# A change to a kernel

A Trainium2 kernel in raw Bass. Each change is traced through the code before it is run; then its result is given, and at the end why.

## The inputs

From the reference program:

~~~python
D_MODEL = 1024
BATCH = 1
SEQ = 256
DEPTH = 2
DEC_BATCH = 1
DEC_SEQ = 256
PAST_LEN = 128
GRID_W = 64
Q_BLOCK = 128
HEAD_DIM = 64
EPS = 1e-6
A_HEADS = 8
A_KV_HEADS = 2
A_GROUP = A_HEADS // A_KV_HEADS
A_WIDTH = A_HEADS * HEAD_DIM
A_KV_WIDTH = A_KV_HEADS * HEAD_DIM
ROT_FREQS = HEAD_DIM // 4
ROPE_THETA = 10000.0
B_HEADS = 4
B_V_DIM = 2 * HEAD_DIM
B_QK_WIDTH = B_HEADS * 2 * HEAD_DIM
B_WIDTH = B_HEADS * B_V_DIM
N_BRANCHES = 2
IN_COLS = A_WIDTH + 2 * A_KV_WIDTH + 2 * B_QK_WIDTH + B_WIDTH + N_BRANCHES * D_MODEL
REL_BUCKETS = 32
REL_MAX_DIST = 128
N_EXPERTS = 16
N_GROUPS = 4
EXPERTS_PER_GROUP = N_EXPERTS // N_GROUPS
TOP_K = 2
D_FF_EXPERT = 512
kernel_name = 'hybrid_gqa_diffattn_grouped_moe_encoder'
_drawn_inputs = setup_inputs
def setup_inputs(seed: int = 0) -> dict:
    key = jax.random.key(seed)
    ks = jax.random.split(key, 32)
    f32 = jnp.float32
    def nrm(k, shape, scale):
        return jax.random.normal(k, shape, f32) * scale
    return {
        'x_prompt': nrm(ks[0], (BATCH, SEQ, D_MODEL), 1.0),
        'x_sample': nrm(ks[1], (DEC_BATCH, DEC_SEQ, D_MODEL), 1.0),
        'c_prompt': nrm(ks[2], (BATCH, D_MODEL), 1.0),
        'c_sample': nrm(ks[3], (DEC_BATCH, D_MODEL), 1.0),
        'w_ada': nrm(ks[4], (DEPTH, D_MODEL, 6 * D_MODEL), 0.5 * D_MODEL ** -0.5),
        'b_ada': nrm(ks[5], (DEPTH, 6 * D_MODEL), 0.02),
        'norm_attn': 1.0 + nrm(ks[6], (DEPTH, D_MODEL), 0.02),
        'norm_ffn': 1.0 + nrm(ks[7], (DEPTH, D_MODEL), 0.02),
        'w_in': nrm(ks[8], (DEPTH, D_MODEL, IN_COLS), D_MODEL ** -0.5),
        'q_norm_a': 1.0 + nrm(ks[9], (DEPTH, HEAD_DIM), 0.02),
        'k_norm_a': 1.0 + nrm(ks[10], (DEPTH, HEAD_DIM), 0.02),
        'lambda_q1': nrm(ks[11], (DEPTH, HEAD_DIM), 0.1),
        'lambda_k1': nrm(ks[12], (DEPTH, HEAD_DIM), 0.1),
        'lambda_q2': nrm(ks[13], (DEPTH, HEAD_DIM), 0.1),
        'lambda_k2': nrm(ks[14], (DEPTH, HEAD_DIM), 0.1),
        'subln_b': 1.0 + nrm(ks[15], (DEPTH, B_V_DIM), 0.02),
        'rel_bias': nrm(ks[16], (REL_BUCKETS, B_HEADS), 0.5),
        'w_branch_a': nrm(ks[17], (DEPTH, A_WIDTH, D_MODEL), A_WIDTH ** -0.5),
        'w_branch_b': nrm(ks[18], (DEPTH, B_WIDTH, D_MODEL), B_WIDTH ** -0.5),
        'w_out': nrm(ks[19], (DEPTH, D_MODEL, D_MODEL), D_MODEL ** -0.5),
        'w_router': nrm(ks[20], (D_MODEL, N_EXPERTS), D_MODEL ** -0.5),
        'router_bias': nrm(ks[21], (N_EXPERTS,), 0.01),
        'w_gate': nrm(ks[22], (DEPTH, N_EXPERTS, D_MODEL, D_FF_EXPERT), D_MODEL ** -0.5),
        'w_up': nrm(ks[23], (DEPTH, N_EXPERTS, D_MODEL, D_FF_EXPERT), D_MODEL ** -0.5),
        'w_down': nrm(ks[24], (DEPTH, N_EXPERTS, D_FF_EXPERT, D_MODEL), D_FF_EXPERT ** -0.5),
        'final_norm': 1.0 + nrm(ks[25], (D_MODEL,), 0.02),
    }
def setup_inputs(seed=0):
    import zlib
    import numpy as np
    out = dict(_drawn_inputs(seed))
    spreads = {}
    factors = {'norm_attn': 3.598,
     'q_norm_a': 8.0,
     'k_norm_a': 5.418,
     'lambda_q1': 3.363,
     'lambda_k1': 3.605,
     'lambda_q2': 3.302,
     'lambda_k2': 3.561,
     'subln_b': 3.761,
     'final_norm': 2.797}
    for name, (base, spread) in spreads.items():
        noise = np.random.default_rng([zlib.crc32(name.encode()), seed]).standard_normal(out[name].shape)
        drawn = base * np.exp(spread * noise) if base else spread * noise
        out[name] = __import__('jax').numpy.asarray(drawn.astype(out[name].dtype))
    for name, factor in factors.items():
        out[name] = (out[name] * factor).astype(out[name].dtype)
    return out
~~~

## The kernel

This version passes the check below. Parts that the changes do not touch are left out, as marked.

~~~python
import math
from contextlib import ExitStack
import numpy as np
import concourse.bass as bass
from concourse import mybir
F32 = mybir.dt.float32
F32R = mybir.dt.float32r
I32 = mybir.dt.int32
ALU = mybir.AluOpType
ACT = mybir.ActivationFunctionType
AX = mybir.AxisListType.X
P = 128
D = 1024
KC = D // P
SEQ = 256
GROUPS = 2
TOK = SEQ * GROUPS
TT = TOK // P
DEPTH = 2
HD = 64
# ... lines 21 to 26 left out
NE = 16
# ... lines 28 to 34 left out
MAX_TILES = 2 * TOK // P + NE
TILE_ROWS = MAX_TILES * P
BUCKETS = 32
BIG = 1e30
CONST_COLS = {}
_at = 0
# ... lines 41 to 47 stand in the diff
KEPT_W = CONST_COLS["bucket"][0]
RING = 6
ADA = MC * P // 512
# ... lines 51 to 63 left out
PARTS_BEFORE = 16
# ... lines 65 to 90 left out
def constants():
# ... lines 92 to 109 left out
    axis = np.where((i % HD) // 32 == 0, 0, 1)
# ... lines 111 to 118 left out
    bucket = np.where(rel > 0, 16, 0) + np.where(n < 8, n, np.minimum(large, 15))
# ... lines 120 to 134 left out
PERIODS = len(PAIRS)
# ... lines 136 to 263 left out
def build_trunk(nc, t_in, y_prompt, y_sample):
    layer_uses_of = [psum_uses(layer_uses(layer)) for layer in range(DEPTH)]
    layer_count = layer_uses_of[DEPTH - 1][1]
# ... lines 267 to 269 left out
    with ctx:
        def sb(name, shape, dt=F32):
            return ctx.enter_context(nc.sbuf_tensor(name, shape, dt))
        def sem(name):
# ... lines 274 to 279 stand in the diff
            hT = under.enter_context(nc.sbuf_tensor("hT", [P, KC, TOK], F32))
        w_lo = [sb(f"w_lo{s}", [P, 4096], F32R) for s in range(4)]
        w_hi = sb("w_hi", [P, W_BUFS, KC, P], F32R)
        x_hi = sb("x_hi", [P, KC, TOK], F32R)
        x_lo = sb("x_lo", [P, KC, TOK], F32R)
        xT = sb("xT", [P, KC, TOK])
        bias = sb("bias", [P, B_HEADS, 2, SEQ])
        rel_rows = bias[:, :, :, :].rearrange("p h t s -> p h (t s)")
        const = sb("const", [P, KEPT_W])
        with ExitStack() as under:
            zone = under.enter_context(nc.sbuf_tensor("zone", [P, 13 * 1024], F32))
# ... lines 291 to 293 left out
        def part(at, n):
            return z[:, at:at + n]
# ... lines 296 to 311 left out
        o_hi = {"ga": [part_r(11264 + 512 * c, TOK) for c in range(4)],
                "gb": [part_r((8192, 8704, 10240, 10752)[c], TOK) for c in range(4)]}
        o_lo = {"ga": [part_r(512 * c, TOK) for c in range(4)], "gb": [part_r(2048 + 512 * c, TOK) for c in range(4)]}
# ... lines 315 to 317 left out
        xg_lo = part_r(8192, 2048).rearrange("p (b c n) -> p b c n", b=2, c=KC)
        y_row = part(10240, 2048).rearrange("p (b d) -> p b d", b=2)
        aT_hi = part_r(12288, 512).rearrange("p (f n) -> p f n", f=FC)
# ... lines 321 to 326 stand in the diff
        relb = part(9216, 4)
        relb_wide = part(9220, 512).rearrange("p (h q) -> p h q", h=B_HEADS)
        bucket = part(9732, 512)
        x_square = part(12288, 1024)
        x_diag = part(11264, TOK).rearrange("p (t n) -> p t n", t=TT)
        x_rms = part(11776, 2 * TT).rearrange("p (i t) -> p i t", i=2)
        gate_rows = ring[1][:, 0:GROUPS * D].rearrange("p (g d) -> p g d", g=GROUPS)
        norm_row = ring[1][:, GROUPS * D:(GROUPS + 1) * D]
        gate_diag = ring[2][:, 0:GROUPS * D].rearrange("p (g c n) -> p g c n", g=GROUPS, c=KC)
        x_squares = ring[2][:, GROUPS * D:(GROUPS + 1) * D]
        with ExitStack() as under:
            tmp = under.enter_context(nc.sbuf_tensor("tmp", [P, 2, TOK], F32))
        br_hi = sb("br_hi", [P, 2, 4, P], F32R)
        root = sb("root", [P, 2, TOK])
        squares = root[:, :, SEQ:TOK]
        silu = tmp
        act_rows = root[:, 0, :]
        rstd = sb("rstd", [P, TOK])
# ... lines 345 to 362 left out
        ob_rms = sb("ob_rms", [P, 2, 2 * PERIODS])
# ... lines 364 to 368 left out
        logits = part(12288, TOK)
        tok_root2 = part(12800, TT)
        tok_rstd2 = part(12808, TT)
        spread_diag = part(8192, TOK).rearrange("p (t n) -> p t n", t=TT)
        beats = part(11392, 512).rearrange("p (i q a b) -> p i q a b", i=2, a=EPG, b=EPG)
        picked = part(11904, (TT + 1) * NE)
        rank = part(11984, (TT + 1) * NE)
# ... lines 376 to 381 stand in the diff
        reached = part(9216, 200).rearrange("p (m i) -> p m i", m=2 * TT)
        in_tile = part(9416, 192).rearrange("p (m i) -> p m i", m=2 * TT)
        at_place = part(4096, 1024).rearrange("p (m r) -> p m r", m=2 * TT)
        row_f = part(9608, 3 * MAX_TILES).rearrange("p (w i) -> p w i", w=3)
        row_i = sb("row_i", [P, 2, MAX_TILES], I32)
        row_now = sb("row_now", [P, 2, 2], I32)
        four = sb("four", [P, 4, TT])
        ends = sb("ends", [P, 2, 8 + NE])
        by_tile = zone[0:1, 10976:10976 + MAX_TILES * NE].rearrange("p (i e) -> p i e", i=MAX_TILES)
        plan_f = sb("plan_f", [1, 4 + MAX_TILES])
        plan_i = sb("plan_i", [1, 4 + MAX_TILES], I32)
# ... lines 393 to 398 left out
        def K(name, rows=P):
            at, n = CONST_COLS[name]
            return const[0:rows, at:at + n]
        names = ["mod_ready", "ada_rows", "x_hi_ready", "x_lo_ready", "w_hi_ready", "w_lo_ready",
                 "vaT_ready", "sq_ready", "sumsq_ready", "xn_ready", "h_ready_a", "h_ready_v", "qkb_ready",
                 "v_ready", "rope_in", "rope_done",                  "oa_ready", "ob_root", "got_weighed", "mix_ready", "ob_ready", "gate_ready", "m_ready", "br_hi_ready", "br_lo_ready",
# ... lines 405 to 409 left out
        S = {n: sem(n) for n in names}
# ... lines 411 to 415 left out
        w_landed = [[sem(f"w_landed{par}{k}") for k in range(3)] for par in range(2)]
        xg_landed = [sem(f"xg_landed{par}") for par in range(2)]
# ... lines 418 to 423 stand in the diff
        sp_passed = sem("sp_passed")
        passed = sem("passed")
# ... lines 426 to 430 left out
        part_used = sem("part_used")
# ... lines 432 to 436 left out
        y_ready = sem("y_ready")
        y_sent = [sem(f"y_sent{par}") for par in range(2)]
        y_stored = [sem(f"y_stored{par}") for par in range(2)]
# ... lines 440 to 443 left out
        in_rel = sem("in_rel")
# ... lines 445 to 470 left out
            def step(self, ins):
                ins.then_inc(self.handle, 1)
                self.n += 1
            def last(self):
                self.eng.wait_ge(self.handle, self.n)
# ... lines 476 to 483 left out
        def pairs_of(eng):
            eng.wait_ge(S["plan_ready"], 1)
            before = eng.value_load(plan_i[0:1, 0:1], min_val=0, max_val=(DEPTH - 1) * MAX_TILES // 2)
            rest = eng.value_load(plan_i[0:1, 2:3], min_val=NE // 2 - 1, max_val=MAX_TILES // 2 - 1)
# ... lines 488 to 499 left out
        def wait_h(eng, c):
            if c in SHIFT_ACT:
                eng.wait_ge(S["h_ready_a"], KC - len(SCALE_DVE) + SHIFT_ACT.index(c) + 1)
            else:
                eng.wait_ge(S["h_ready_v"], [k for k in range(KC) if k not in SHIFT_ACT].index(c) + 1)
        @block.sync
        def _(sp):
            def load(layer, b):
                dst = ring[SLOT[b]][:, :]
                if b.startswith("ada"):
                    src = t_in["w_ada"][layer:layer + 1, :, int(b[3:]) * 512:(int(b[3:]) + 1) * 512]\
                        .rearrange("o (p k) n -> p (o k) n", k=KC)
                    dst = dst.rearrange("p (k n) -> p k n", k=KC)
                elif b in W_IN:
                    at, n = W_IN[b]
                    src = t_in["w_in"][layer:layer + 1, :, at:at + n].rearrange("o (k p) n -> p (o k) n", p=P)
                    dst = dst[:, 0:KC * n].rearrange("p (k n) -> p k n", k=KC)
                elif b == "bra":
                    src = t_in["w_branch_a"][layer:layer + 1, :, :].rearrange("o (k p) n -> p (o k) n", p=P)
                    dst = dst.rearrange("p (k n) -> p k n", k=A_GROUP)
                elif b == "brb":
                    src = t_in["w_branch_b"][layer:layer + 1, :, :].rearrange("o (k p) n -> p (o k) n", p=P)
                    dst = dst.rearrange("p (k n) -> p k n", k=B_HEADS)
                else:
                    half = int(b[2:])
                    src = t_in["w_out"][layer:layer + 1, :, half * 512:(half + 1) * 512]\
# ... lines 526 to 534 stand in the diff
                                 y_dram.rearrange("(j t p) d -> p j t d", j=2, p=P)[:, :, t, :])\
                      .then_inc(got_rows[t], 16)
            for t in range(TT):
                x_in = t_in[("x_prompt", "x_sample")[t // 2]]
                sp.dma_start(got[0][:, t, :], x_in[0, (t % 2) * P:(t % 2 + 1) * P, :]).then_inc(in_x[t], 16)
            for layer in range(DEPTH):
                sp.wait_ge(planned, layer + 1)
                nc.sync.sem_inc(sp_passed, 1)
                before = sp.value_load(plan_i[0:1, 1:2], min_val=0, max_val=DEPTH * MAX_TILES // 2)
                for b in BLOCKS:
                    if not TURN[b]:
                        par = 0 if SLOT[b] in EXPERT_SLOTS[0] else 1
                        left = LAST_PARTS[par][EXPERT_SLOTS[par].index(SLOT[b])]
                        sp.wait_ge(part_used, before * 12 + PARTS_BEFORE - left)
# ... lines 549 to 554 stand in the diff
                for k, (name, s) in enumerate(zip(("w_gate", "w_up", "w_down"), EXPERT_SLOTS[0])):
                    sp.wait_ge(used[s], layer * SLOT_BLOCKS[s] + SLOT_BLOCKS[s])
                    sp.dma_start(ring[s][:, :].rearrange("p (k n) -> p k n", k=(KC, KC, FC)[k]),
                                 t_in[name][layer:layer + 1, 0, :, :].rearrange("o (k p) n -> p (o k) n", p=P))\
                      .then_inc(w_landed[0][k], 16)
                def load_weights(k, e, par):
                    name = ("w_gate", "w_up", "w_down")[k]
                    sp.dma_start(ring[EXPERT_SLOTS[par][k]][:, :].rearrange("p (k n) -> p k n", k=(KC, KC, FC)[k]),
                                 t_in[name][layer:layer + 1, e, :, :]
# ... lines 564 to 566 left out
                sp.wait_ge(used[s], layer * SLOT_BLOCKS[s] + SLOT_BLOCKS[s])
                load_weights(0, slice(1, 2), 1)
                load_weights(1, slice(1, 2), 1)
                sp.wait_ge(planned, layer + 2)
                nc.sync.sem_inc(sp_passed, 1)
                done_before = sp.value_load(plan_i[0:1, 0:1], min_val=0, max_val=(DEPTH - 1) * MAX_TILES // 2)
                rest = sp.value_load(plan_i[0:1, 2:3], min_val=NE // 2 - 1, max_val=MAX_TILES // 2 - 1)
                def expert_of(tile):
                    return sp.value_load(plan_i[0:1, bass.ds(tile + 4, 1)], min_val=0, max_val=NE - 1)
                sp.wait_ge(part_used, PARTS_BEFORE + done_before * 12 + 2)
                load_weights(2, slice(1, 2), 1)
                def expert(p, par):
                    at = (done_before + p) * 12 + 2 + 6 * par
                    e = expert_of(p * 2 + par + 2)
                    for k, after in enumerate((0, 2, 6)):
                        sp.wait_ge(part_used, PARTS_BEFORE + at + after)
                        load_weights(k, bass.ds(e, 1), par)
                with sp.Fori(0, rest) as p:
                    for par in range(2):
                        expert(p, par)
            sp.wait_ge(planned, DEPTH + 1)
            pairs = sp.value_load(plan_i[0:1, 1:2], min_val=0, max_val=DEPTH * MAX_TILES // 2)
            sp.wait_ge(part_used, pairs * 12 + PARTS_BEFORE - 12)
# ... lines 590 to 595 stand in the diff
                sp.dma_start(out[0, (t % 2) * P:(t % 2 + 1) * P, :], got[0][:, t, :]).then_inc(stored, 16)
            sp.wait_ge(stored, 16 * TT)
        @block.tensor
        def _(pe):
# ... lines 600 to 611 left out
            def in_group(key, n, first=False, before=0):
# ... lines 613 to 616 left out
                for k in range(KC):
                    if first:
                        pe.wait_ge(S["x_lo_ready"], before + k + 1)
# ... lines 620 to 622 left out
            def first_groups():
                for n, k in FIRST_GROUPS:
# ... lines 625 to 628 left out
                    if n % 2 == 0:
                        pe.wait_ge(S["x_lo_ready"], k + 1)
# ... lines 631 to 659 left out
            nc.tensor.sem_inc(part_used, PARTS_BEFORE)
# ... lines 661 to 698 left out
            for layer in range(DEPTH):
# ... lines 700 to 759 left out
                pe.wait_ge(S["v_ready"], 1)
# ... lines 761 to 772 left out
                def scores_b(k):
                    c, g = B_UNITS[k]
                    if k == 0:
                        pe.wait_ge(S["qkb_ready"], 8)
                        pe.wait_ge(S["v_ready"], 5)
# ... lines 778 to 926 left out
                def gate_or_up(k_, par, q, at, buffers=part_hi):
# ... lines 928 to 937 left out
                    ins.then_inc(part_used, 1)
                def down(par, q, at):
# ... lines 940 to 950 left out
                    ins.then_inc(part_used, 1)
# ... lines 952 to 957 left out
                def expert(p, par, last=False):
# ... lines 959 to 976 left out
                    pe.wait_ge(y_ready, n + 1)
                    down(par, (buf[d], 0), at + d)
                    down(par, (buf[d + 1], 1), at + d + 1)
                before, rest = pairs_of(pe)
# ... lines 981 to 1000 left out
            pe.wait_ge(y_ready, (before + rest) * 2 + 3)
# ... lines 1002 to 1007 left out
            for t in range(TT):
                pe.wait_ge(gated, t + 1)
                for half in range(2):
                    done(final_use, ("x_tok", t, half),
                         mm(bank[X_BANKS[t][half]][:, :], K("ident"), got[0][:, t, half * 512:(half + 1) * 512],
                            start=False, stop=True))
        @block.scalar
        def _(act):
            af = nc.scalar.activation
            act.dma_start(const[:, :], t_in["const"][:, 0:KEPT_W]).then_inc(in_const, 16)
            act.dma_start(cg[:, 0, :], t_in["c_prompt"].rearrange("o (p k) -> p (o k)", k=KC)).then_inc(in_c, 16)
            act.dma_start(cg[:, 1, :], t_in["c_sample"].rearrange("o (p k) -> p (o k)", k=KC)).then_inc(in_c, 16)
            act.dma_start(rows_in[0:96, 0, :], t_in["b_ada"].rearrange("l (m d) -> (l m) d", d=P)).then_inc(in_rows, 16)
            at = 0
            for name, n in (("norm_attn", 16), ("norm_ffn", 16)):
                act.dma_start(rows_in[at:at + n, 1, :], t_in[name].rearrange("l (c d) -> (l c) d", d=P))\
                    .then_inc(in_rows, 16)
                at += n
            act.dma_start(rows_in[32:34, 1, :], t_in["subln_b"]).then_inc(in_rows, 16)
            for at, name in ((34, "q_norm_a"), (36, "k_norm_a")):
# ... lines 1028 to 1034 stand in the diff
            for par in range(2):
                nc.scalar.sem_inc(y_stored[par], 16)
            for t in range(TT):
                act.wait_ge(in_x[t], 16)
                af(x_square, got[0][:, t, :], ACT.Square, accum_out=x_rms[:, 0, t:t + 1]).then_inc(x_mean, 1)
# ... lines 1040 to 1043 left out
            af(x_rms[:, 1, :], x_rms[:, 0, :], ACT.Sqrt, bias=eps[:, 0:1], scale=1.0 / D).then_inc(x_mean, 1)
# ... lines 1045 to 1066 left out
            def high_part(layer, n):
# ... lines 1068 to 1070 left out
                if c == 0 or n == QKV_GROUPS - 4:
                    wait_landed(act, layer, b)
                    nc.scalar.sem_inc(passed, 1)
# ... lines 1074 to 1079 left out
            def norm_split(layer):
                for what in SPLIT_ORDER:
# ... lines 1082 to 1094 left out
                    if c not in SCALE_DVE:
                        ins.then_inc(S["h_ready_a"], 1)
                        act.wait_ge(S["h_ready_a"], [k for k in range(KC) if k not in SCALE_DVE].index(c) + 1)
# ... lines 1098 to 1114 left out
            for layer in range(DEPTH):
                layer_use = layer_uses_of[layer][0]
                if layer:
                    nc.scalar.drain().then_inc(arrived, 1)
                    act.wait_ge(go, layer)
                    nc.scalar.sem_inc(passed, 1)
# ... lines 1121 to 1180 left out
                def branch_high(n):
# ... lines 1182 to 1184 left out
                    if j == 0:
                        wait_landed(act, layer, "br" + gate[1])
                        nc.scalar.sem_inc(passed, 1)
# ... lines 1188 to 1211 left out
                def values_b_out(k, own):
                    c, g = B_UNITS[k]
                    ps = wait_full(act, use, ("values_b", k))
                    for t in range(2):
                        af(squares[:, t, 0:P], ps[:, t * P:(t + 1) * P], ACT.Square, scale=inv_b[:, k % 2, 0, t:t + 1],
                           accum_out=ob_rms[:, 0, 2 * k + t:2 * k + t + 1]).then_inc(S["act_own"], 1)
# ... lines 1218 to 1305 left out
                def high(k, p, par, h, buf, at):
                    act.wait_ge(part_used, PARTS_BEFORE + at + 1 - len(part_hi))
# ... lines 1308 to 1320 left out
                def expert_begin(p, par, last=False):
# ... lines 1322 to 1325 left out
                    act.wait_ge(part_used, PARTS_BEFORE + at)
# ... lines 1327 to 1332 left out
                def expert_end(p, par, last=False):
# ... lines 1334 to 1342 left out
                    act.wait_ge(part_used, PARTS_BEFORE + at + (4 if ends_here else 6))
                    act.wait_ge(y_stored[par], (before + p) * 16 + 16)
                    for half in range(2):
                        ins = nc.scalar.copy(y_row[:, par, half * 512:(half + 1) * 512], bank[2 + half][:, :])
                    ins.then_inc(y_ready, 1)
# ... lines 1348 to 1356 left out
                nc.scalar.sem_inc(passed, 1)
                high(0, 0, 1, 0, 2, before * 12 + 4)
                expert_begin(0, 0)
                before, rest = pairs_of(act)
# ... lines 1361 to 1378 left out
            def tok_rms(t):
                for half in range(2):
                    ps = wait_full(act, final_use, ("x_tok", t, half))
                    af(x_squares[:, half * 512:(half + 1) * 512], ps[:, :], ACT.Square,
                       accum_out=four[:, half, t:t + 1]).then_inc(tok_squares, 1)
                act.wait_ge(tok_squares, 3 * t + 2)
                af(four[:, 2, t:t + 1], four[:, 0, t:t + 1], ACT.Identity, bias=eps[:, 0:1], scale=1.0 / D)\
                    .then_inc(tok_squares, 1)
                act.wait_ge(tok_squares, 3 * t + 3)
                af(four[:, 3, t:t + 1], four[:, 1, t:t + 1], ACT.Sqrt, bias=four[:, 2, t:t + 1], scale=1.0 / D)\
                    .then_inc(tok_root, 1)
            for t in range(TT):
# ... lines 1391 to 1399 stand in the diff
            v = nc.vector
            own0 = Own(dve, zeroed)
# ... lines 1402 to 1409 left out
            def bias_table():
                dve.wait_ge(in_rel, 16 * 2)
                v.tensor_copy(relb_wide[0:BUCKETS, :, :],
                              relb[0:BUCKETS, :].unsqueeze(2).to_broadcast([BUCKETS, B_HEADS, P])).then_inc(set_bias, 1)
            def lam_products():
# ... lines 1415 to 1418 left out
                v.tensor_reduce(lam_s[:, 0, :, :], lam_pr, AX, ALU.add).then_inc(set_dve, 1)
# ... lines 1420 to 1458 left out
            def low_part(n):
                b, c = W_GROUPS[n]
                dve.wait_ge(S["w_hi_ready"], n + 1)
                v.tensor_tensor(group_view(w_lo[SLOT[b]], b, c), group_view(ring[SLOT[b]], b, c),
                                w_hi[:, n % W_BUFS, :, :].bitcast(F32), ALU.subtract).then_inc(S["w_lo_ready"], 1)
            def norm_scale(c):
                if c not in SCALE_DVE:
                    v.tensor_tensor(hT[:, c, :], xT[:, c, :], rstd[:, :], ALU.mult).then_inc(S["xn_ready"], 1)
# ... lines 1467 to 1472 left out
            def norm_low(c):
                dve.wait_ge(S["x_hi_ready"], c + 1)
                if c not in SCALE_DVE:
                    v.tensor_tensor(x_lo[:, c, :], hT[:, c, :], x_hi[:, c, :].bitcast(F32), ALU.subtract)\
                        .then_inc(S["x_lo_ready"], 1)
# ... lines 1478 to 1482 left out
                ins.then_inc(S["x_lo_ready"], 1)
# ... lines 1484 to 1504 left out
            def ada_finish(own, which, m0, m1):
# ... lines 1506 to 1511 left out
                own.step(v.scalar_tensor_tensor(mul1[:, which, :, :], mod[:, sc_:sc_ + KC, :], 1.0,
                                                cur[:, at:at + KC].unsqueeze(2).to_broadcast([P, KC, GROUPS]),
                                                ALU.add, ALU.mult))
# ... lines 1515 to 1521 left out
            def add_gated(use, key, j, which):
                ps = wait_full(dve, use, key)
                for g in range(GROUPS):
                    x = xT[:, j, g * SEQ:(g + 1) * SEQ]
                    ins = v.scalar_tensor_tensor(x, ps[:, g * SEQ:(g + 1) * SEQ],
                                                 mod[:, 3 * KC * which + 2 * KC + j, g:g + 1], x, ALU.mult, ALU.add)
                freed(ins, use, key)
# ... lines 1529 to 1535 stand in the diff
                    add_gated(use, ("back", c), c, 1)
                for n in range(1, W_BUFS):
                    low_part(n)
            for layer in range(DEPTH):
# ... lines 1540 to 1549 left out
                if layer == 0:
# ... lines 1551 to 1558 left out
                    own.step(v.tensor_copy(rstd[:, :], ps[:, :]))
                    own.last()
                    v.sem_inc(free[use[("sumsq", 0)][0]], 1)
# ... lines 1562 to 1568 stand in the diff
                    ada_sum(own, i)
                ada_finish(own, 0, 0, 4 * ADA_FIRST)
                if layer:
# ... lines 1572 to 1585 left out
                for q in QKV_ORDER:
# ... lines 1587 to 1612 left out
                    elif q == "turn_va" or q[:2] == "vb":
# ... lines 1614 to 1617 left out
                        v.sem_inc(S["v_ready"], 1)
# ... lines 1619 to 1622 left out
                def branch_low(n):
# ... lines 1624 to 1627 left out
                    v.tensor_tensor(w_lo[at][:, :].rearrange("p (k n) -> p k n", k=4)[:, :, cols],
                                    ring[at][:, :].rearrange("p (k n) -> p k n", k=4)[:, :, cols],
                                    br_hi[:, n % 2, :, :].bitcast(F32), ALU.subtract).then_inc(S["br_lo_ready"], 1)
# ... lines 1631 to 1726 left out
                def merged_low(c):
                    dve.wait_ge(S["x_hi_ready"], KC + c + 1)
                    v.tensor_tensor(x_lo[:, c, :], mT[:, c, :], x_hi[:, c, :].bitcast(F32), ALU.subtract)\
                        .then_inc(S["x_lo_ready"], 1)
                for n, (gate, y, j) in enumerate(steps):
# ... lines 1732 to 1745 left out
                    if y == "yb":
# ... lines 1747 to 1749 left out
                        v.tensor_tensor(mT[:, j, :], mT[:, j, :], root[:, j % 2, :], ALU.add)\
# ... lines 1751 to 1760 left out
                dve.wait_ge(S["root_ready"], 1)
                own.step(v.reciprocal(tok_rstd2, tok_root2))
                own.last()
                v.tensor_tensor(spread_diag, K("ident").unsqueeze(1).to_broadcast([P, TT, P]),
                                tok_rstd2.unsqueeze(2).to_broadcast([P, TT, P]), ALU.mult).then_inc(S["diag2_ready"], 1)
                norm_apply(own, wait_full(dve, use, "spread2"))
                own.last()
                dve.wait_ge(S["xn_ready"], KC + len(SHIFT_ACT))
                v.sem_inc(free[use["spread2"][0]], 1)
                earlier = pairs_until(dve, layer)
                first_gate = EXPERT_SLOTS[0][0]
                def first_gate_low(h):
                    dve.wait_ge(part_hi_ready, earlier * 12 + h + 1)
                    cols = slice(h * 2048, (h + 1) * 2048)
                    v.tensor_tensor(w_low[first_gate][:, cols], ring[first_gate][:, cols], gate_hi_first[h].bitcast(F32),
                                    ALU.subtract).then_inc(part_lo_ready, 1)
# ... lines 1777 to 1779 left out
                own.step(v.tensor_tensor(biased[:, :, :], sc[:, :, :], rb[:, :].unsqueeze(1).to_broadcast([P, TT, NE]),
                                         ALU.add))
                own.last()
                quad = biased[:, :, :].rearrange("p t (g e) -> p (t g) e", e=EPG)
                sm = [small[:, i, :] for i in range(10)]
# ... lines 1785 to 1853 left out
                for t in range(TT):
                    v.tensor_scalar(in_first[:, t, :], K("place"), rank[:, t * NE:t * NE + 1],
                                    picked[:, t * NE:t * NE + 1], ALU.is_equal, ALU.mult).then_inc(S["first_ready"], 1)
# ... lines 1857 to 1871 left out
                end = ends[:, a, 8:8 + NE]
# ... lines 1873 to 1899 left out
                own.step(v.tensor_tensor(in_tile, in_tile, K("tok_no").unsqueeze(2).to_broadcast([P, 2 * TT, MAX_TILES]),
                                         ALU.mult))
# ... lines 1902 to 1919 left out
                def expert(p, par, last=False):
# ... lines 1921 to 1930 left out
                    dve.wait_ge(part_used, PARTS_BEFORE + at + 2)
# ... lines 1932 to 1985 left out
                for j in range(2):
                    own.step(v.tensor_reduce(gw[:, j, :], wide[:, 1 + j, :, :], AX, ALU.add))
                own.last()
                own.step(v.tensor_tensor(four[:, 1, :], gw[:, 0, :], gw[:, 1, :], ALU.add))
                own.last()
                own.step(v.reciprocal(four[:, 2, :], four[:, 1, :]))
                own.last()
# ... lines 1993 to 1998 stand in the diff
                    for par in range(2):
                        expert(p, par)
                for par in range(2):
                    expert(rest, par, last=True)
            dve.wait_ge(part_used, (before + rest) * 12 + (PARTS_BEFORE + 12 - 8))
            for g in range(GROUPS):
# ... lines 2005 to 2013 stand in the diff
                v.tensor_tensor(got[0][:, t, :], got[0][:, t, :], gate_rows[:, t // 2, :], ALU.mult).then_inc(gated, 1)
            def scaled_rows(t):
# ... lines 2016 to 2018 left out
                for half in range(2):
                    ps = wait_full(dve, final_use, ("x_tok", t, half))
                    cols = slice(half * 512, (half + 1) * 512)
# ... lines 2022 to 2027 stand in the diff
            gated_sum(3)
            for t in range(1, TT):
                scaled_rows(t)
        @block.gpsimd
        def _(pool):
            for v, name in enumerate(("lambda_q1", "lambda_k1", "lambda_q2", "lambda_k2")):
                pool.dma_start(lam_in[:, v, :, :].rearrange("p l d -> p (l d)"),
                               t_in[name].rearrange("l d -> (l d)").partition_broadcast(P)).then_inc(in_pool, 16)
            pool.dma_start(w_rout[:, :, :], t_in["w_router"].rearrange("(k p) e -> p k e", p=P)).then_inc(in_pool, 16)
            pool.dma_start(rb[:, :], t_in["router_bias"].partition_broadcast(P)).then_inc(in_pool, 16)
            for layer in range(DEPTH):
                if layer:
                    pool.wait_ge(go, layer)
                    nc.gpsimd.sem_inc(passed, 1)
                if layer == 0:
                    pool.wait_ge(rel_ready, 1)
                    pool.dma_start(rel_dram, rel_rows).then_inc(rel_out, 16)
                    pool.wait_ge(rel_out, 16)
                    for t in range(2):
# ... lines 2047 to 2052 stand in the diff
                def gather(par, index):
                    pool.indirect_dma_start(xg[:, par, :], None, h2_dram,
                                            bass.IndirectOffsetOnAxis(ap=index, axis=0),
                                            bounds_check=TOK - 1, oob_is_err=False).then_inc(xg_landed[par], 16)
                def scatter(par, index):
                    pool.indirect_dma_start(y_dram, bass.IndirectOffsetOnAxis(ap=index, axis=0), y_row[:, par, :],
                                            None, bounds_check=2 * TOK - 1, oob_is_err=False).then_inc(y_sent[par], 16)
                pool.wait_ge(S["index_ready"], 1)
                pool.wait_ge(h2_out, layer * (16 * TT) + 16 * TT)
                nc.gpsimd.sem_inc(passed, 1)
                gather(1, row_i[:, 0, 1:2])
                before, rest = pairs_of(pool)
                def index_of(which, tile, par):
                    now = row_now[:, which, par:par + 1]
                    nc.gpsimd.tensor_copy(now, row_i[:, which, bass.ds(tile, 1)]).then_inc(index_now, 1)
                    nc.gpsimd.drain()
                    return now
                def fetch(p, par):
                    pool.wait_ge(xgT_done, (before + p) * 2 + par + 1)
                    nc.gpsimd.sem_inc(passed, 1)
                    gather(par, index_of(0, p * 2 + par + 2, par))
                def send(p, par):
                    index = index_of(1, p * 2 + par, par)
                    pool.wait_ge(y_ready, (before + p) * 2 + par + 2)
                    nc.gpsimd.sem_inc(passed, 1)
                    scatter(par, index)
                def sent(p, par):
                    pool.wait_ge(y_sent[par], (before + p) * 16 + 16)
                    nc.gpsimd.sem_inc(y_stored[par], 16)
                fetch(0, 0)
                send(0, 0)
                with pool.Fori(0, rest - 1) as p:
                    fetch(p, 1)
                    sent(p, 0)
                    send(p, 1)
                    fetch(p + 1, 0)
                    sent(p, 1)
                    send(p + 1, 0)
                fetch(rest - 1, 1)
                sent(rest - 1, 0)
                send(rest - 1, 1)
                sent(rest - 1, 1)
# ... lines 2095 to 2101 stand in the diff
        "w_branch_b", "w_out", "w_router", "router_bias", "w_gate", "w_up", "w_down", "final_norm"]
def kernel(**inputs):
    import concourse.bacc as bacc
    from concourse.bass_utils import run_bass_kernel_spmd
    nc = bacc.Bacc("TRN2", target_bir_lowering=False, num_devices=1)
    arrays, t_in = {}, {}
    given = {name: np.ascontiguousarray(inputs[name]) for name in _INS}
    given["const"] = constants()
    for name, a in given.items():
        arrays[f"in_{name}"] = a
        t_in[name] = nc.dram_tensor(f"in_{name}", a.shape, mybir.dt.from_np(a.dtype), kind="ExternalInput").ap()
    outs = [nc.dram_tensor(f"out_{i}", (1, SEQ, D), F32, kind="ExternalOutput").ap() for i in range(2)]
    build_trunk(nc, t_in, *outs)
    r = run_bass_kernel_spmd(nc, [arrays], core_ids=[0])
    return tuple(r.results[0][f"out_{i}"] for i in range(2))
~~~

## The check

Each version is built for the chip and then run in the instruction-level simulator with its race detector on. The run must end, and the outputs must be finite and agree with the reference within bounds. A version can fail by a data race, a semaphore race, a deadlock, NaN or inf, wrong values, a read of memory that it has not written, or a refusal by the build. The simulator fills memory that was never written with NaN and refuses most reads of bytes that still belong to an earlier tile.

## Change 1, to the kernel above

~~~diff
--- before.py
+++ after.py
@@ -41,7 +41,7 @@
 for _name, _n in (("ident", P), ("ones", P), ("bd64", P), ("rot", P), ("tri", P), ("cos", SEQ), ("sin", SEQ),
                   ("lower", EPG * EPG), ("tile_no", MAX_TILES), ("tile_at", MAX_TILES + 1), ("place", P),
                   ("expert_at", NE), ("later_at", NE), ("first_of", MAX_TILES),
-                  ("tok_no", 2 * TOK // P), ("by_expert", NE), ("bucket", 512)):
+                  ("tok_no", 2 * TOK // P), ("by_expert", NE), ("bucket", 512), ("zeros", D)):
     CONST_COLS[_name] = (_at, _n)
     _at += _n
 CONST_W = _at
@@ -274,6 +274,7 @@
             return ctx.enter_context(nc.semaphore(name))
         h2_dram = nc.dram_tensor("rows_by_token", (TOK, D), F32, kind="Internal").ap()
         y_dram = nc.dram_tensor("y_by_choice", (2 * TOK, D), F32, kind="Internal").ap()
+        y_last = [nc.dram_tensor(f"y_of_last_tile{l}", (TOK, D), F32, kind="Internal").ap() for l in range(DEPTH)]
         rel_dram = nc.dram_tensor("bias_by_distance", (P, B_HEADS, 512), F32, kind="Internal").ap()
         with ExitStack() as under:
             ring = [under.enter_context(nc.sbuf_tensor(f"ring{s}", [P, 4096], F32)) for s in range(RING)]
@@ -321,6 +322,7 @@
         aT_lo = part_r(12800, 512).rearrange("p (f n) -> p f n", f=FC)
         got_both = part(0, 8192).rearrange("p (j t d) -> p j t d", j=2, t=TT)
         got = (part(0, 4096).rearrange("p (t d) -> p t d", t=TT), part(4096, 4096).rearrange("p (t d) -> p t d", t=TT))
+        got_last = part(8192, 4096).rearrange("p (t d) -> p t d", t=TT)
         rows_in = part(8192, 256).rearrange("p (b d) -> p b d", b=2)
         lam_in = part(8448, 512).rearrange("p (v l d) -> p v l d", v=4, l=DEPTH)
         lam_pr = part(8960, 256).rearrange("p (v l d) -> p v l d", v=2, l=DEPTH)
@@ -376,6 +378,7 @@
         order_in = part(12064, 64)
         first_two = part(12128, 64)
         gw = sb("gw", [P, 2, TT])
+        gw_last = ob_rms[:, 0, 0:TT]
         in_first = tmp[:, 1, :].rearrange("p (t n) -> p t n", t=TT)
         slots = part(11368, 2 * TT).rearrange("p (i t) -> p i t", i=2)
         slot_place = part(11376, 4 * TT).rearrange("p (i m) -> p i m", i=2)
@@ -418,6 +421,8 @@
         h2_out = sem("h2_out")
         index_now = sem("index_now")
         got_rows = [sem(f"got_rows{t}") for t in range(TT)]
+        last_rows = [sem(f"last_rows{t}") for t in range(TT)]
+        zero_out = sem("zero_out")
         arrived = sem("arrived")
         go = sem("go")
         planned = sem("planned")
@@ -526,9 +531,15 @@
                         .rearrange("o (k p) n -> p (o k) n", p=P)
                     dst = dst.rearrange("p (k n) -> p k n", k=KC)
                 sp.dma_start(dst, src).then_inc(landed[SLOT[b]], 16)
+            def load_last_back(pairs, layer):
+                sp.wait_ge(y_stored[1], pairs * 16 + 16)
+                nc.sync.sem_inc(sp_passed, 1)
+                for t in range(TT):
+                    sp.dma_start(got_last[:, t, :], y_last[layer - 1][t * P:(t + 1) * P, :]).then_inc(last_rows[t], 16)
             def load_rows_back(pairs, layer):
-                for par in range(2):
-                    sp.wait_ge(y_stored[par], pairs * 16 + 16)
+                sp.wait_ge(part_used, pairs * 12 + PARTS_BEFORE - 2)
+                sp.wait_ge(y_stored[0], pairs * 16 + 16)
+                sp.wait_ge(y_stored[1], pairs * 16)
                 nc.sync.sem_inc(sp_passed, 1)
                 for t in range(TT):
                     sp.dma_start(got_both[:, :, t, :],
@@ -549,6 +560,7 @@
                         nc.sync.sem_inc(sp_passed, 1)
                     if b == "qa" and layer:
                         load_rows_back(before, layer)
+                        load_last_back(before, layer)
                     if TURN[b]:
                         sp.wait_ge(used[SLOT[b]], layer * SLOT_BLOCKS[SLOT[b]] + TURN[b])
                     load(layer, b)
@@ -590,6 +602,7 @@
             nc.sync.sem_inc(sp_passed, 1)
             sp.dma_start(norm_row, t_in["final_norm"].partition_broadcast(P)).then_inc(in_norm_row, 16)
             load_rows_back(pairs, DEPTH)
+            load_last_back(pairs, DEPTH)
             for t in range(TT):
                 sp.wait_ge(y_rows, 2 * t + 2)
                 out = (y_prompt, y_sample)[t // 2]
@@ -1028,7 +1041,7 @@
                 act.dma_start(rows_in[at:at + 2, 1, :].rearrange("l (two d) -> l two d", two=2),
                               t_in[name].rearrange("l (o d) -> l o d", o=1).to_broadcast([DEPTH, 2, HD]))\
                     .then_inc(in_rows, 16)
-            act.dma_start(bucket[0:BUCKETS, :], t_in["const"][0:BUCKETS, KEPT_W:CONST_W]).then_inc(in_rel, 16)
+            act.dma_start(bucket[0:BUCKETS, :], t_in["const"][0:BUCKETS, KEPT_W:KEPT_W + 512]).then_inc(in_rel, 16)
             act.dma_start(relb[0:BUCKETS, :], t_in["rel_bias"]).then_inc(in_rel, 16)
             nc.scalar.sem_inc(silu_ready, 1)
             nc.scalar.sem_inc(y_ready, 1)
@@ -1391,9 +1404,7 @@
                 act.wait_ge(got_rows[t], DEPTH * 16)
                 af(got[0][:, t, :], got[0][:, t, :], ACT.Identity, scale=gw[:, 0, t:t + 1])\
                     .then_inc(S["got_weighed"], 1)
-                if t >= 2:
-                    tok_rms(t - 2)
-            for t in range(TT - 2, TT):
+            for t in range(TT):
                 tok_rms(t)
         @block.vector
         def _(dve):
@@ -1529,7 +1540,12 @@
             def combine(own, use, layer, nth):
                 for t in range(TT):
                     dve.wait_ge(S["got_weighed"], nth * TT + t + 1)
-                    v.scalar_tensor_tensor(got[0][:, t, :], got[1][:, t, :], gw[:, 1, t:t + 1], got[0][:, t, :],
+                    own.step(v.scalar_tensor_tensor(got[0][:, t, :], got[1][:, t, :], gw[:, 1, t:t + 1],
+                                                    got[0][:, t, :], ALU.mult, ALU.add))
+                for t in range(TT):
+                    dve.wait_ge(last_rows[t], layer * 16)
+                    own.last()
+                    v.scalar_tensor_tensor(got[0][:, t, :], got_last[:, t, :], gw_last[:, t:t + 1], got[0][:, t, :],
                                            ALU.mult, ALU.add).then_inc(S["mix_ready"], 1)
                 low_part(0)
                 for c in range(KC):
@@ -1562,7 +1578,6 @@
                     for c in range(1, KC, 2):
                         b, n = use[("back", c)]
                         dve.wait_ge(free[b], n + 1)
-                own.step(v.memset(by_tile[:, 0, :], 0.0))
                 own.step(v.tensor_copy(cur[:, :], params[:, layer, :]))
                 own.last()
                 for i in range(ADA_FIRST):
@@ -1993,6 +2008,25 @@
                 for j in range(2):
                     own.step(v.tensor_tensor(gw[:, j, :], gw[:, j, :], four[:, 2, :], ALU.mult))
                 own.last()
+                def mask_last():
+                    own.step(v.tensor_scalar(sm[0][:, 0:1], end[:, NE - 1:NE], 0.5, NE / 2 - 0.75, ALU.mult, ALU.add))
+                    own.last()
+                    own.step(v.tensor_copy(sm[1][:, 0:1].bitcast(I32), sm[0][:, 0:1]))
+                    own.last()
+                    own.step(v.tensor_copy(sm[2][:, 0:1], sm[1][:, 0:1].bitcast(I32)))
+                    own.last()
+                    own.step(v.tensor_scalar(sm[0][:, 0:1], sm[2][:, 0:1], 2.0, 2.0, ALU.mult, ALU.add))
+                    own.last()
+                    own.step(v.tensor_scalar(sm[3][:, 0:2 * TT], slot_place[:, 0, :], sm[0][:, 0:1], None,
+                                             ALU.is_equal))
+                    own.last()
+                    weights = gw[:, :, :].rearrange("p j t -> p (j t)")
+                    own.step(v.tensor_tensor(sm[4][:, 0:2 * TT], weights, sm[3][:, 0:2 * TT], ALU.mult))
+                    own.last()
+                    own.step(v.tensor_tensor(weights, weights, sm[4][:, 0:2 * TT], ALU.subtract))
+                    own.step(v.tensor_tensor(gw_last, sm[4][:, 0:TT], sm[4][:, TT:2 * TT], ALU.add))
+                    own.last()
+                mask_last()
                 low(0, 1, 0, 2, before * 12 + 4)
                 before, rest = pairs_of(dve)
                 with dve.Fori(0, rest) as p:
@@ -2005,9 +2039,14 @@
                 for c in range(KC):
                     v.tensor_scalar(gate_diag[:, g, c, :], K("ident"), mod[:, 5 * KC + c, g:g + 1], None, ALU.mult)\
                         .then_inc(diag_ready, 1)
-            def gated_sum(t):
+            def choices_sum(t):
                 dve.wait_ge(S["got_weighed"], TT + t + 1)
                 own.step(v.scalar_tensor_tensor(got[0][:, t, :], got[1][:, t, :], gw[:, 1, t:t + 1], got[0][:, t, :],
+                                                ALU.mult, ALU.add))
+                own.last()
+            def gated_sum(t):
+                dve.wait_ge(last_rows[t], DEPTH * 16)
+                own.step(v.scalar_tensor_tensor(got[0][:, t, :], got_last[:, t, :], gw_last[:, t:t + 1], got[0][:, t, :],
                                                 ALU.mult, ALU.add))
                 own.last()
                 dve.wait_ge(gate_rows_ready, 2 * GROUPS)
@@ -2022,6 +2061,8 @@
                     v.scalar_tensor_tensor(got[0][:, t, cols], ps[:, :], four[:, 0, t:t + 1], norm_row[:, cols],
                                            ALU.mult, ALU.mult).then_inc(y_rows, 1)
             dve.wait_ge(in_norm_row, 16)
+            for t in range(TT):
+                choices_sum(t)
             for t in range(3):
                 gated_sum(t)
             scaled_rows(0)
@@ -2047,6 +2088,12 @@
                         src = bass.AP(tensor=rel_dram.tensor, offset=SEQ - 1 - t * P,
                                       ap=[[B_HEADS * 512 - 1, P], [512, B_HEADS], [1, SEQ]])
                         pool.dma_start(bias[:, :, t, :], src).then_inc(rel_back, 16)
+                    pool.wait_ge(S["v_ready"], 5)
+                    zeros = t_in["const"][:, CONST_COLS["zeros"][0]:CONST_COLS["zeros"][0] + D]
+                    for to in [y_dram] + y_last:
+                        for t in range(to.shape[0] // P):
+                            pool.dma_start(to[t * P:(t + 1) * P, :], zeros).then_inc(zero_out, 16)
+                    pool.wait_ge(zero_out, 16 * (2 + DEPTH) * TT)
                 for t in range(TT):
                     pool.wait_ge(S["rows_ready"], TT + t + 1)
                     pool.dma_start(h2_dram[t * P:(t + 1) * P, :], rows_tok[:, t, :]).then_inc(h2_out, 16)
@@ -2095,7 +2142,11 @@
                 send(rest, 0)
                 sent(rest, 0)
                 nc.gpsimd.sem_inc(arrived, 1)
-                send(rest, 1)
+                index = index_of(0, rest * 2 + 1, 1)
+                pool.wait_ge(y_ready, (before + rest) * 2 + 3)
+                nc.gpsimd.sem_inc(passed, 1)
+                pool.indirect_dma_start(y_last[layer], bass.IndirectOffsetOnAxis(ap=index, axis=0), y_row[:, 1, :],
+                                        None, bounds_check=TOK - 1, oob_is_err=False).then_inc(y_sent[1], 16)
                 sent(rest, 1)
 _INS = ["x_prompt", "x_sample", "c_prompt", "c_sample", "w_ada", "b_ada", "norm_attn", "norm_ffn", "w_in", "q_norm_a",
         "k_norm_a", "lambda_q1", "lambda_k1", "lambda_q2", "lambda_k2", "subln_b", "rel_bias", "w_branch_a",
~~~

### Trace

1. The hunks, in order.
   - `CONST_COLS` gains `("zeros", D)` after `bucket`. `KEPT_W` is unchanged and `CONST_W` grows by 1024.
   - `y_last` is two DRAM tensors of (512, 1024).
   - `got_last` is zone columns 8192 to 12287.
   - `gw_last` is `ob_rms[:, 0, 0:4]`.
   - New semaphores are `last_rows[0..3]` and `zero_out`.
   - SP gets `load_last_back`. `load_rows_back` now waits for part_used at -2, y_stored[0] in full and y_stored[1] one pair short. Both layer ends call the two loaders.
   - The `bucket` DMA source is cut to 512 columns.
   - ACT weighs all four row tiles before any `tok_rms`.
   - DVE `combine` has two loops. The `by_tile[:, 0, :]` memset is removed. `mask_last` is new. The final sum is split into `choices_sum` and `gated_sum`.
   - Pool writes zeros to `y_dram` and `y_last` in layer 0, and the last tile is scattered to `y_last[layer]` with token indices.

2. Constants. The `bucket` DMA moves 512 columns into `bucket`, which is 512 wide, so shapes agree. `zeros` is read only from DRAM, as `[P, 1024]` against a destination of 128 rows by 1024. How `constants()` fills columns without an explicit entry is left out.

3. Count of the zero fills. `y_dram` has 1024 rows, so 8 DMAs; each `y_last` has 4, so 8 more. The total is 16, and `16 * (2 + DEPTH) * TT` = 256 = 16 × 16. All 16 may share the semaphore because the wait is for the full total. Pool passes that wait before any scatter, so fills precede scatters.
   The added wait `v_ready` ≥ 5 has a known satisfiable level, since PE waits for 5 in the same layer. Pool signals `arrived` only later in the layer, so it has passed this wait before signalling.

4. Are rows of `y_dram` that no scatter writes harmful? Choices in the last tile leave their `y_dram` rows at zero in layer 0 and at an old finite value in layer 1. Their weight in `gw` is w - w·1 = 0, so the product is zero. `y_last` has its own tensor per layer and starts at zero.

5. Index for the last scatter. `index_of(0, rest * 2 + 1, 1)` writes `row_now[:, 0, 1:2]`. The earlier reader is the gather of the same tile, from `fetch(rest - 1, 1)`. Is that gather finished?
   PE part order, derived from SP's reload offsets (0, 2, 6 from at = 2), is g0 1-2, u0 3-4, g1 5-6, d0 7-8, u1 9-10, and d1 11-12 in the last pair. ACT signals y of tile (rest, 0) only at at + 6 = 8, which is after g1. g1 consumes the gathered rows, so the gather has landed. Pool passed that y_ready in `send(rest, 0)` before overwriting the index. Ordered.

6. Uniqueness and bounds. A token chooses an expert once, so token numbers within one tile do not repeat. Empty places need an index above 511 to be dropped. The gather carries the same `bounds_check=TOK - 1, oob_is_err=False`, which fits, but the lines forming `row_f` are left out.
   The wait `(before + rest) * 2 + 3` equals `send`'s formula with par = 1. `y_sent[1]` still receives one 16 per pair, so `sent(rest, 1)` matches.

7. `mask_last` arithmetic. Its constant is 7.25. If `end[NE-1]` counts tiles beyond the first 16, e = 0 gives 7.25 → 7, e = 1 gives 7.75 → 8, and e = 2 gives 8.25 → 8. These equal `rest` = 7 + ceil(e/2). The minimum agrees with `min_val=NE // 2 - 1`.
   The comparison value is 2·rest + 2, while the last tile is 2·rest + 1. Is it off by one? `reached` has 25 columns per slot against 24 in `in_tile`; a sum over `reached` that counts the bound at zero gives tile + 1. That numbering would agree. The line writing `slot_place` is left out.
   Each dependent DVE pair has `own.last()` between. The last two steps both only read `sm[4]` and write different tensors.

8. Lifetime of `slot_place` (11376 onward). `y_row[:, 1]` covers 11264 to 12287. Its first write needs tile (0, 1) computed, which needs `low(0, 1, 0, 2, ...)`, issued after `mask_last`. `y_row[:, 0]` ends at 11263 and does not touch it. Where `small` lies is not printed.
   `gw_last` sits in `ob_rms`, written by ACT in attention. This layer's attention precedes routing. The next layer's attention needs x, hence `combine` and its `mix_ready`, so the four values survive until read.

9. Does ACT read masked `gw`? ACT waits on `got_rows`, which follow y_stored, y_ready, PE parts and DVE low parts issued after `mask_last` has waited for itself. Ordered.

10. Early read-back into zone 0 to 8191. The part_used level is pairs·12 + 14, ten parts into the last pair, so up of tile 1 is used and only its down remains. Does down still read that region? `w_lo` covers slots 0 to 3, and the low halves of slots 4 and 5 may lie in this zone. If they are gate and up of par 1, -2 is the exact bound. The definitions of `w_low` and `EXPERT_SLOTS` are left out.
    For `y_dram`, even tiles are all stored. y_stored[1] ≥ pairs·16, starting from 16, means every odd tile but the last, and the last goes elsewhere.

11. `got_last` overlaps `xg_lo`, `y_row` and `by_tile`. `load_last_back` waits y_stored[1] = pairs·16 + 16, so the last scatter has read `y_row[:, 1]`. `y_row[:, 0]` was covered by y_stored[0]. PE's `xg_lo` reads precede the last y. In layer 1, the next users of the zone follow all four `mix_ready`.

12. The removed memset. Is `by_tile[:, 0, :]` left unwritten? It covers columns 10976 to 10991 in partition 0. `o_hi["gb"][3]` covers 10752 to 11263 and is written in attention after the memset, before routing. Routing therefore cannot have depended on those zeros. The memset would also have raced with the `got_last` DMA in layer 1.

13. Semaphore levels. `last_rows[t]` reaches 16 for layer 1 and 32 at the end; DVE waits `layer * 16` and `DEPTH * 16`. `got_weighed` levels are unchanged. `combine` increments `mix_ready` four times, after both sums.
    One extra `sp_passed` increment occurs per call; no printed line waits on `sp_passed`.

14. Deadlock at the end. ACT weighs four tiles, needing only `got_rows`. DVE `choices_sum` needs those four, then `gated_sum(0)` needs `last_rows[0]`. PE then runs and ACT `tok_rms(0)` follows. No cycle. In the second loop of `combine`, `own.last()` covers the same-engine read after write.

15. Weighing. No certain fault appears. The riskiest new access is the read-back into zone 0 to 8191 while the last down still runs, closed as far as printed by `sp.wait_ge(part_used, pairs * 12 + PARTS_BEFORE - 2)`. Remaining doubt lies in `slot_place` numbering, empty-place indices and the buffers of the last down. The forecast is a pass.

Verdict before the run: it passes the check (chance of passing: 77 in 100).

### Result

The version passed the check.

## Why change 1 passed

A near version failed with a data race:

~~~text
RaceCondition: Single-core race (core 0)
WRITE(hT) without proper synchronization with prior op READ(x_lo) which is PE instruction #131, but this WRITE is only synchronized with PE instructions through #90.
Prior Instruction I-677 :  PE Matmult out=[dt.float32@bank3_set:[[512, 128], [1, 512]]] in=[dt.float32r@x_lo_set+512:[[4096, 128], [1, 512]], dt.float32r@w_hi_set+3200:[[4096, 128], [1, 128]]] start_tensor_calc=False stop_tensor_calc=False tile_size=(128, 128) tile_position=(0, 0) 
Current Instruction I-10395 :  PL Memset wait:S[x_lo_ready]>=8 out=[dt.float32@hT_set:[[4096, 128], [1, 1024]]] mode=Const constant=0  update:S[zero_set]++1
~~~

From that version to this one (the hunks that bear on the fault; 3 others are left out):

~~~diff
--- before.py
+++ after.py
@@ -42,5 +42,5 @@
                   ("lower", EPG * EPG), ("tile_no", MAX_TILES), ("tile_at", MAX_TILES + 1), ("place", P),
                   ("expert_at", NE), ("later_at", NE), ("first_of", MAX_TILES),
-                  ("tok_no", 2 * TOK // P), ("by_expert", NE), ("bucket", 512)):
+                  ("tok_no", 2 * TOK // P), ("by_expert", NE), ("bucket", 512), ("zeros", D)):
     CONST_COLS[_name] = (_at, _n)
     _at += _n
@@ -1782,5 +1779,4 @@
                 v.tensor_tensor(spread_diag, K("ident").unsqueeze(1).to_broadcast([P, TT, P]),
                                 tok_rstd2.unsqueeze(2).to_broadcast([P, TT, P]), ALU.mult).then_inc(S["diag2_ready"], 1)
-                dve.wait_ge(zero_out, 16 * (2 + DEPTH) * TT)
                 norm_apply(own, wait_full(dve, use, "spread2"))
                 own.last()
@@ -2093,8 +2089,6 @@
                                       ap=[[B_HEADS * 512 - 1, P], [512, B_HEADS], [1, SEQ]])
                         pool.dma_start(bias[:, :, t, :], src).then_inc(rel_back, 16)
-                    pool.wait_ge(S["x_lo_ready"], KC)
-                    nc.gpsimd.memset(hT[:, 0:2, :], 0.0).then_inc(zero_set, 1)
-                    pool.wait_ge(zero_set, 1)
-                    zeros = hT[:, 0:2, :].rearrange("p c t -> p (c t)")
+                    pool.wait_ge(S["v_ready"], 5)
+                    zeros = t_in["const"][:, CONST_COLS["zeros"][0]:CONST_COLS["zeros"][0] + D]
                     for to in [y_dram] + y_last:
                         for t in range(to.shape[0] // P):
~~~

The near version made its zeros in SBUF. Pool waited on `x_lo_ready` for `KC`, then ran `nc.gpsimd.memset(hT[:, 0:2, :], 0.0)`. The message reports that memset (`S[x_lo_ready]>=8`, 1024 columns of `hT_set`) as unordered with PE instruction #131, I-677, which reads `x_lo`. The two names share bytes: `hT` is allocated after the six `ring` buffers in an `under` scope that closes before `x_lo` is allocated, and `w_lo`, `w_hi` (4096 columns in the message) and `x_hi` together take the same 24576 columns as the ring, so `x_lo` lands on `hT`.

The semaphore is raised by DVE when a chunk of `x_lo` has been written. It says nothing of PE having read it, and the checker finds Pool synchronised with PE only through #90. The deciding rule, from code and message, is that a producer's count does not free a buffer for overwriting.

This version takes `zeros = t_in["const"][:, CONST_COLS["zeros"][0]:CONST_COLS["zeros"][0] + D]`, a DRAM input that no printed instruction writes. The fill therefore touches no SBUF, and DVE's wait on `zero_out` before `norm_apply` can go. The new wait on `v_ready` for 5 guards no source buffer. What still matters is `pool.wait_ge(zero_out, 16 * (2 + DEPTH) * TT)`: 8 + 4 + 4 = 16 DMAs give 256, so every fill lands before a scatter.

On a chip. No chip run of this version is shown, and a pass in the simulator leaves that open.

The trace in hindsight. The forecast was right. Steps 2 and 3 decided the fill: a DRAM source, and a full-total wait before the scatters. They never asked what an SBUF source would overwrite, which is the danger the near run shows. No step's conclusion is shown false. Step 5's part order rests on the left-out PE loop: SP reloads the par 1 down weights at 8 + 6 = 14, which suggests parts 1-2 of the last pair are the previous pair's down; its conclusion for tile 1's gate does not depend on that. Step 7's tile numbering, step 6's empty-place index, step 8's `small`, step 10's buffers of the last down and step 11's next zone users were left-out lines; the pass settles them for the simulator on the tested inputs.

To carry over. When a helper engine borrows an SBUF buffer as scratch, check that its wait counts the last reader of every name sharing those bytes and not merely the writer; a constant read from a DRAM input removes that overwrite.
